# A change to a kernel

A Trainium2 kernel in raw Bass. Each change is traced through the code before it is run; then its result is given, and at the end why.

## The inputs

From the reference program:

~~~python
D_MODEL = 1024
BATCH = 1
SEQ = 128
DEPTH = 2
DEC_BATCH = 1
DEC_SEQ = 1024
PAST_LEN = 128
GRID_W = 64
N_RET_LAYERS = (DEPTH + 1) // 2
N_ATT_LAYERS = DEPTH // 2
HY_W = D_MODEL // 2
HY_EMB = 33
HY_BANDS = (HY_EMB - 1) // 2
HY_FF = 64
HY_TARGET = 1e-2
HY_FAST = 0.3
HY_SLOW = 1.5
RET_W = D_MODEL // 2
RET_HEADS = 4
RET_HEAD_DIM = RET_W // RET_HEADS
RET_CHUNK = 128
DIFF_HEADS = 8
DIFF_HEAD_DIM = D_MODEL // (2 * DIFF_HEADS)
Q_BLOCK = 128
ROPE_BASE = 10000.0
N_EXPERTS = 16
EC_FACTOR = 2
EXPERT_FF = 1024
EVEN_IN = 3 * HY_W + 4 * RET_W
EPS = 1e-6
kernel_name = "hyena_retnet_diffattn_ec_diffusion_step"
~~~

The reference program's inputs, by name, type and shape:

~~~text
x_prompt: float32 [1, 128, 1024]
x_sample: float32 [1, 1024, 1024]
state_ret: float32 [1, 1, 2, 4, 128, 128]
cache_k: float32 [1, 1, 128, 8, 128]
cache_v: float32 [1, 1, 128, 8, 128]
c: float32 [1, 1024]
c_ctx: float32 [1024]
w_mod: float32 [2, 1024, 6144]
b_mod: float32 [2, 6144]
norm1_g: float32 [2, 1024]
norm2_g: float32 [2, 1024]
w_in_even: float32 [1, 1024, 3584]
hy_short_w: float32 [1, 3, 1536]
hy_short_b: float32 [1, 1536]
hy_f1_w: float32 [1, 33, 64]
hy_f1_b: float32 [1, 64]
hy_freq1: float32 [1, 64]
hy_f2_w: float32 [1, 64, 64]
hy_f2_b: float32 [1, 64]
hy_freq2: float32 [1, 64]
hy_f3_w: float32 [1, 64, 2048]
hy_bias: float32 [1, 2, 512]
ret_decay: float32 [1, 2, 4]
w_out_even: float32 [1, 1024, 1024]
w_in_odd: float32 [1, 1024, 3072]
lam_q1: float32 [1, 64]
lam_k1: float32 [1, 64]
lam_q2: float32 [1, 64]
lam_k2: float32 [1, 64]
subln_g: float32 [1, 128]
w_out_odd: float32 [1, 1024, 1024]
moe_router: float32 [2, 1024, 16]
moe_wg: float32 [2, 16, 1024, 1024]
moe_wu: float32 [2, 16, 1024, 1024]
moe_wd: float32 [2, 16, 1024, 1024]
final_g: float32 [1024]
~~~

## The kernel

This version passes the check below. Parts that the changes do not touch are left out, as marked.

~~~python
from contextlib import ExitStack
import itertools
import math
import numpy as np
import concourse.bass as bass
from concourse import mybir
ALU = mybir.AluOpType
ACT = mybir.ActivationFunctionType
AX = mybir.AxisListType
F32 = mybir.dt.float32
I32 = mybir.dt.int32
U32 = mybir.dt.uint32
P = 128
# ... lines 14 to 20 left out
AH = 8
NE = 16
CAPL, CAPC = 2 * LAT // NE, 2 * CTX // NE
# ... lines 24 to 30 left out
def tables():
# ... lines 32 to 38 left out
    for name, f, sg in (("cos", np.cos, np.ones(512)), ("sin", np.sin, side)):
# ... lines 40 to 89 left out
def build(nc, a, out, tab):
    with ExitStack() as ctx:
        def sb(name, shape, dt=F32):
            return ctx.enter_context(nc.sbuf_tensor(name, shape, dt))
        made = {}
        shared = {"n10.": ("n.", 0), "n20.": ("n.", 1), "n11.": ("n.", 2), "n21.": ("n.", 3), "z.": ("n.", 4),
                  "o0.": ("o.", 0), "o1.": ("o.", 1), "e0.": ("e.", 0), "e1.": ("e.", 1),
                  "m0.": ("m.", 0), "m1.": ("m.", 1)}
        adds = {"n.ssq": T, "n.var": 3, "n.std": 3, "n.xn": T, "n.tA": T, "n.tD": T, "n.evA": T, "n.evD": T,
                "n.y": 0, "n.g": 0,
                "o.g": 4, "o.gev": 4, "o.mm": 2 * T, "o.x": 2 * T, "o.x_out": 16 * 8, "o.xn_out": 16 * 8,
                "m.big_free": 1,
                "e.tab": 64, "e.lg": 4, "e.lpart": 3, "e.sub": 1, "e.exp": 1, "e.aff": 1, "e.at": 3, "e.affT": 3,
                "e.aft_out": 16, "e.bc0": 7 * 16, "e.bc1": 8 * 16, "e.oh": NE, "e.ranked": NE, "e.ix": NE,
                "e.pe_ctx": 15, "e.act_ctx": 14, "e.dve_ctx": 4,
                "e.fr": NE, "e.frev": NE, "e.idx": NE, "e.xs0": 8 * 16, "e.xs1": 8 * 16, "e.ti": 2 * NE, "e.te": 2 * NE,
                "e.gu": 8 * NE, "e.sg": 8 * NE, "e.hid": 8 * NE, "e.d": 8 * NE, "e.dn": 8 * NE,
                "e.to": NE, "e.rows": NE, "e.added": 16 * NE, "e.scattered": NE}
        N_SPLIT = 6
        carried = {"e.cast": ("e.pe_ctx", 0), "e.cb": ("e.pe_ctx", 1), "e.cx": ("e.pe_ctx", 5), "e.c0": ("e.pe_ctx", 10),
                   "e.c1": ("e.pe_ctx", 11), "e.cm": ("e.pe_ctx", 13),
                   "e.cbev": ("e.act_ctx", 0), "e.cxev": ("e.act_ctx", 4), "e.c0ev": ("e.act_ctx", 9),
                   "e.c1ev": ("e.act_ctx", 12), "e.coh": ("e.dve_ctx", 0), "e.xctx": ("e.dve_ctx", 2),
                   "a.kt": ("r.kt", T), "a.s": ("r.stmm", 16), "a.t": ("r.sc", T), "a.pv": ("h.x", 8),
                   "a.ckT": ("r.ktev", T), "a.tev": ("r.oev", T), "a.e": ("h.vtev", 24), "h.xt": ("f.h3", 36), "h.cx": ("f.abs", 36), "h.cs": ("f.acc", 18), "f.f3w": ("f.ones", 1),
                   "h.Y": ("f.taps", 36), "h.uw": ("f.dftmm", 18), "h.yc": ("f.sum", 2), "h.xh": ("f.fold", 2),
                   "h.cxev": ("p.u", 12), "h.ycev": ("f.arg", 2), "h.yev": ("f.sin", 2), "h.u0b": ("f.hb", 16),
                   "t.w": ("f.spec", 18), "t.h": ("f.ones", 2), "t.acc": ("c.colT", 2), "a.cs": ("c.colT", 2 + 5 * N_SPLIT), "a.cnm": ("c.cols", 2), "a.ce": ("c.scond", 1), "a.ca": ("mod.zero", 1),
                   "a.ct": ("mod.rows", 24), "a.ctev": ("mod.rowev", 24), "a.cv_mm": ("mod.cols", 24),
                   "a.con": ("mod.colev", 24), "a.cvar": ("f.h12", 2), "a.cstd": ("r.da", 7),
                   "a.nm": ("r.sm", T), "a.a": ("r.qf", 8), "a.oev": ("r.on", T), "a.var": ("r.var", 1)}
        def common(name):
            head, _, tail = name.partition(".")
            pre, k = shared.get(head + ".", (head + ".", 0))
            name = pre + tail if _ else name
            base, off = carried.get(name, (name, 0))
            return base, off + (k * adds[base] if k else 0), name
        def s(name):
            name = common(name)[0]
            if name not in made:
                made[name] = ctx.enter_context(nc.semaphore(name))
            return made[name]
        ahead = {"e.dn": 1, "e.to": 1, "e.rows": 1, "e.hid": 1, "e.scattered": 1}
        def at(name, value):
            base, off, name = common(name)
            return s(base), value + off + ahead.get(name, 0)
        ring = sb("ring", [P, NS, U])
        hT = sb("hT", [P, DK * NT])
        yT = sb("yT", [P, DK * NT])
        big = sb("big", [P, 2 * T * D])
        misc = sb("misc", [P, 2048])
        ident = sb("ident_sb", [P, P])
        colA = sb("colA", [P, P])
        colB = sb("colB", [P, 80])
        modc = sb("modc", [P, 2, 48, 2])
        amul = sb("amul", [P, 2, 2, 8, 2])
        scond = sb("scond", [P, 8, 2])
# ... lines 147 to 157 left out
        ones = gstf[:, 0:P]
        gmv = gstf[:, 0:72].rearrange("p (j c) -> p j c", c=2)
        ps = ctx.enter_context(nc.psum_tensor("ps", [P, 8, 512], F32))
        def bank(b, n=1):
# ... lines 162 to 173 left out
        def w_units(w, cols):
            return [unit(w[:, c:c + 512].rearrange("(k p) n -> p k n", p=P)) for c in cols]
# ... lines 176 to 201 left out
        swap_unit = unit(None)
        ctx_unit = unit(None)
# ... lines 204 to 206 left out
        def slot(n):
            return ring[:, n % NS, :]
        def landed(eng, n, more=0):
            eng.wait_ge(*at(f"slot{n % NS}_landed", 16 * (n // NS + 1) + more))
        def free(ins, n):
            ins.then_inc(s(f"slot{n % NS}_free"), 1)
# ... lines 213 to 249 left out
        qfb = [yT[:, i:i + 1024].rearrange("p (d n) -> p d n", d=2) for i in (1024, 3072)]
        vdec = yT[:, 2048:3072].rearrange("p (d n) -> p d n", d=2)
        sctx = yT[:, 3072:4096].rearrange("p (d n) -> p d n", d=2)
        bnb = yT[:, 4096:4312].rearrange("p (j c) -> p j c", c=6)
        zT = [big[:, i * 4608:(i + 1) * 4608].rearrange("p (c t) -> p c t", c=4) for i in range(2)]
        vt = [hT[:, 4096:5248], hT[:, 2048:3200]] + [big[:, 13824 + 1152 * (i % 4):14976 + 1152 * (i % 4)] for i in range(2, 8)]
        yb = [big[:, 9216 + 2048 * i:11264 + 2048 * i] for i in range(2)]
        xe = yT[:, 2304:4352].rearrange("p (e f c) -> p e f c", e=4, f=2)
        spec = [hT[:, 2048 * i:2048 * i + 2048].rearrange("p (r f c) -> p r f c", r=4, f=2) for i in range(3)]
        wb = hT[:, 6144:8192].rearrange("p (e f c) -> p e f c", e=4, f=2)
        specc = hT[:, 8192:8704].rearrange("p (b f c) -> p b f c", b=2, f=2)
        xcev = hT[:, 8704:9216].rearrange("p (b f c) -> p b f c", b=2, f=2)
        hbrow = yT[:, 5760:6784].rearrange("p (l n) -> p l n", l=1)
        kctx = misc[:, :].rearrange("p (o f c) -> p o f c", o=2, f=2)
        grow = misc[:, :].rearrange("p (g d) -> p g d", g=2)
        kTa = big[:, 0:9216].rearrange("p (h t) -> p h t", h=AH)
        va = big[:, 9216:18432].rearrange("p (t d) -> p t d", t=T)
        qTa = yTv
        cosT = misc[:, 0:1024]
        sinT = misc[:, 1024:2048]
        eb = hT[:, 0:4608].rearrange("p (b m k) -> p b m k", b=2, m=2)
        aT = hT[:, 4608:5760]
        oh = hT[:, 5760:6784].rearrange("p (t d) -> p t d", t=8)
        cv = hT[:, 6912:7936]
        ohs = [misc[:, 0:1024].rearrange("p (t d) -> p t d", t=8), oh]
# ... lines 275 to 281 stand in the diff
        cxaT = slot(ctx_unit)[:, 2048:3072].rearrange("p (h q) -> p h q", h=AH)
        cxo = slot(ctx_unit)[:, 3072:4096].rearrange("p (h d) -> p h d", h=AH)
        cxnm = gstf[:, 96:112].rearrange("p (m h) -> p m h", m=2)
        cxsum = gstf[:, 112:128].rearrange("p (m h) -> p m h", m=2)
        cxinv = gstf[:, 128:144].rearrange("p (m h) -> p m h", m=2)
        cxssq, cxvar, cxstd, cxr = (gstf[:, 144 + 8 * i:152 + 8 * i] for i in range(4))
        ckrow = misc[:, 0:1024]
        xs = [big[:, i * D:(i + 1) * D] for i in range(2)]
        xsT = [big[:, 4096 + i * 1152:4096 + (i + 1) * 1152].rearrange("p (k c) -> p k c", k=8) for i in range(2)]
        hid = big[:, 6400:7552].rearrange("p (k c) -> p k c", k=8)
        sg = [big[:, 7552 + i * CAP:7552 + (i + 1) * CAP] for i in range(2)]
        orow = [big[:, 9216 + i * D:9216 + (i + 1) * D] for i in range(2)]
        bc = [big[:, 13312 + i * LAT:13312 + (i + 1) * LAT] for i in range(2)]
        xc = hT[:, 0:2048].rearrange("p (e k c) -> p e k c", e=NE, k=DK)
        oc = hT[:, 2048:4096].rearrange("p (d n) -> p d n", d=DK)
        octr = hT[:, 4096:6144].rearrange("p (g d) -> p g d", g=2)
        gc = hT[:, 6144:6400]
        gcT = hT[:, 6400:6656].rearrange("p (g n) -> p g n", g=2)
        ohc = hT[:, 6656:6912]
        cmp_ = hT[:, 6912:8448]
        cntc = hT[:, 8448:8480].rearrange("p (a e) -> p a e", a=2)
        rankc = hT[:, 8480:8496]
        aff = yT[:, 0:144].rearrange("p (t e) -> p t e", t=T)
        affm = yT[:, 144:288].rearrange("p (t e) -> p t e", t=T)
        affT = yT[0:NE, 512:512 + NT]
# ... lines 307 to 328 left out
        for i in range(2):
            start_plan += [("sine", i, 0), ("mod", next(mods), 0)]
        for o in range(2):
            for j in range(2 * T):
                start_plan.append(("tap", o, j))
                if j % 6 in (1, 5):
                    start_plan.append(("mod", next(mods), 0))
            start_plan.append(("sum", o, 0))
            for j in range(9):
                start_plan.append(("dft", o, j))
                if j % 4 < (3, 2)[o] and j < 8:
                    start_plan.append(("mod", next(mods), 0))
# ... lines 341 to 353 left out
        for p, sp_ in split.items():
            sp_["sums"] = [slot(n)[:, 2048 * i:2048 * i + 2048].rearrange("p (k t) -> p k t", k=4)
                           for n in held[p][:2] for i in range(2)]
        split["p."]["last_sum"] = [v.rearrange("p (k t) -> p k t", k=2) for v in split["p."]["last_sum"]]
        def quadrant(n, o, d):
            return slot(n).rearrange("p (k n) -> p k n", k=DK)[:, 4 * d:4 * d + 4, 256 * o:256 * o + 256]
# ... lines 360 to 369 left out
        steps = [(h, q) for h in range(AH) for q in range(8)]
# ... lines 371 to 393 left out
        def _(sp):
            def first(dst, src, name):
                sp.dma_start(dst, src).then_inc(s(name), 16)
            def load(n):
                src, ready = units[n]
                if n in held["p."][2:] + held["q."][2:]:
                    sp.sem_inc(s(f"slot{n % NS}_landed"), 16)
# ... lines 401 to 403 left out
                if n >= NS:
                    sp.wait_ge(*at(f"slot{n % NS}_free", n // NS))
                if src is None:
                    sp.sem_inc(s(f"slot{n % NS}_landed"), 16)
                    return
                dst = slot(n) if len(src.shape) == 2 else slot(n).rearrange("p (k n) -> p k n", k=src.shape[1])
                sp.dma_start(dst, src).then_inc(s(f"slot{n % NS}_landed"), 16)
            def experts(l):
                base = exp_units[l]
                def pair(i, last):
                    for ee in range(2):
                        for j in range(6):
                            n = base + 6 * ee + j
                            sp.wait_ge(*at(f"slot{n % NS}_free", n // NS + 3 * i))
                            sp.dma_start(slot(n).rearrange("p (k n) -> p k n", k=DK),
                                         expert_src(l, 2 * i + ee, j).rearrange("(k p) n -> p k n", p=P)
                                         ).then_inc(s(f"slot{n % NS}_landed"), 16)
# ... lines 421 to 450 left out
        def _(pool):
            def ld(dst, src, name):
                pool.dma_start(dst, src).then_inc(s(name), 16)
            pool.sem_inc(s("e.scattered"), ahead["e.scattered"])
            both = a["hy_f3_w"][0].rearrange("p (o d c) -> p o d c", o=2, d=2)
            for to in (slice(0, 64), slice(64, P)):
                ld(f3w[to], both[:, :, 0, :], "c.small")
                ld(f3b[to], both[:, :, 1, :], "c.small")
            ld(f1w[:, 64:P], a["hy_f1_w"][0], "c.small")
            ld(f2w[:, 64:P], a["hy_f2_w"][0], "c.small")
            for i, name in enumerate(("hy_f1_b", "hy_freq1", "hy_f2_b", "hy_freq2")):
                ld(fcol[64:P, i:i + 1], a[name][0].rearrange("(p o) -> p o", o=1), "c.small")
            ld(small[:, :], tab["small"], "c.small")
            ld(cdft[:, :, :], tab["ctx_dft"], "c.small")
            pool.wait_ge(*at("c.rows", 16 * 9))
            pool.wait_ge(*at("f.in", 16 * 7))
            ld(fwd_c, tab["fwd_cos"], "f.dft")
            ld(fwd_s, tab["fwd_sin"], "f.dft")
            pool.wait_ge(*at("f.sin", 2))
            ld(hbrow, a["hy_bias"].rearrange("l o c -> l (o c)").partition_broadcast(P), "f.hb")
            def load_x(src_l, src_c, tiles=range(T)):
                for t in tiles:
                    src = src_l[t * P:(t + 1) * P, :] if t < 8 else src_c
                    ld(X[:, t, :], src, f"x{t}.landed")
            for o in range(2):
                if o == 1:
                    load_x(a["x_sample"][0], a["x_prompt"][0], (8, 7, 6, 5))
                for u in range(4):
                    kt, f = u // 2, u % 2
                    pool.wait_ge(*at("f.spec", 9 * o + 2 * u + 2))
# ... lines 481 to 485 left out
                pool.wait_ge(*at("f.spec", 9 * (o + 1)))
# ... lines 487 to 491 left out
            ld(rtab, tab["decay"], "r.tab")
            ld(dk[:, 0:1, :], a["ret_decay"].rearrange("o d h -> o (d h)").partition_broadcast(P), "r.tab")
            for i, name in enumerate(("lam_q1", "lam_k1", "lam_q2", "lam_k2")):
                ld(lamv[:, i:i + 1, :], a[name].partition_broadcast(P), "r.tab")
# ... lines 496 to 502 left out
            for d, dst in ((0, sfwd), (1, sbwd[:, 7, :])):
                ld(dst.rearrange("p (h n) -> p h n", h=RH),
# ... lines 505 to 510 left out
            ld(zT[0][:, 0, :], ud[0], "h.u0")
            ld(zT[0][:, 1:4, :], ud[1:4].rearrange("c p t -> p c t"), "h.u0b")
            ld(zT[1], ud[4:8].rearrange("c p t -> p c t"), "h.u1")
            ld(kctx, kcd, "h.kctx")
            def hyena():
                ch = Chain(pool, "pool.chain")
                tt = nc.gpsimd.tensor_tensor
                def context(i):
# ... lines 519 to 533 left out
                    tt(gs_, gs_, t1, ALU.add).then_inc(s("h.cs"), 1)
                    pool.wait_ge(*at("h.cs", i + 1))
                context(0)
                for i in range(8):
                    if i < 7:
                        context(i + 1)
                    if 2 <= i < 6:
# ... lines 541 to 543 left out
                        ld(zT[1][:, i - 2, :], ud[8 + i - 2], "h.u2")
            hyena()
            def after_mixer(l):
# ... lines 547 to 549 left out
                for tiles in by_three:
# ... lines 551 to 555 left out
                    if tiles[0] == 6:
                        pool.wait_ge(*at(f"o{l}.mm", 18))
                        m = f"e{l}."
                        ld(rw.rearrange("p (k e) -> p k e", k=DK),
                           a["moe_router"][l].rearrange("(k p) e -> p k e", p=P), m + "tab")
                        ld(pick, tab["pick"], m + "tab")
                        ld(lower, tab["lower"], m + "tab")
                        ld(iota, tab["iota"], m + "tab")
# ... lines 564 to 595 left out
                    pool.indirect_dma_start(
                        out=xd, out_offset=bass.IndirectOffsetOnAxis(ap=idx[:, e % 2, 0:1], axis=0), in_=orow[e % 2],
                        in_offset=None, compute_op=ALU.add).then_inc(s(m + "added"), 16)
                    pool.wait_ge(*at(m + "added", 16 * e + 16))
                    pool.sem_inc(s(m + "scattered"), 1)
            after_mixer(0)
            experts(0)
            load_x(xd, None, range(8))
            pool.wait_ge(*at("e0.xctx", 2))
            pool.dma_start(xcd, X[:, 8, :]).then_inc(s("x8.stored"), 16)
            ld(misc[:, 0:2048].rearrange("p (a n) -> p a n", a=2), tab["rope"], "a.rope")
            def swap_halves(h):
                b = h % 2
                if h >= 2:
                    pool.wait_ge(*at("a.s", 2 * 8 * (h - 1)))
                for lo in (0, 64):
                    to, of = slice(lo, lo + 64), slice(64 - lo, 128 - lo)
                    ld(qTs[b][to, :], qTa[of, h, 0:LAT], f"a.sw{b}")
                    ld(kTs[b][to, :], kTa[of, h, 512:LAT], f"a.sw{b}")
            pool.wait_ge(*at("q.rope", 16))
            landed(pool, swap_unit)
            swap_halves(0)
            ld(ckrow, a["cache_k"][0, 0].rearrange("t h d -> t (h d)"), "a.ck")
            swap_halves(1)
            pool.wait_ge(*at("a.kctx", 2))
# ... lines 621 to 626 stand in the diff
            pool.wait_ge(*at("q.mm", mm_of("q.", len(odd_jobs) - 1)))
            ld(cv, a["cache_v"][0, 0].rearrange("t h d -> t (h d)"), "a.cv")
            def norm_head(ch, h):
                pool.wait_ge(*at("a.var", h + 1))
                x, y, w = gstf[:, 48:56], gstf[:, 60:68], gstf[:, 72:80]
                tt = nc.gpsimd.tensor_tensor
                ch(nc.gpsimd.tensor_scalar(y.bitcast(I32), y.bitcast(I32), -1.0, float(0x5f3759df), ALU.mult, ALU.add))
                for _ in range(4):
                    ch(tt(w, y, y, ALU.mult))
                    ch(tt(w, w, x, ALU.mult))
                    ch(nc.gpsimd.tensor_scalar(w, w, -0.5, 1.5, ALU.mult, ALU.add))
                    ch(tt(y, w, y, ALU.mult))
                r = y.rearrange("p (t o) -> p t o", o=1).to_broadcast([P, 8, P])
                tt(ohs[h % 2], ohs[h % 2], r, ALU.mult).then_inc(s("a.on"), 1)
                pool.wait_ge(*at("a.on", h + 1))
            roots = Chain(pool, "pool.roots")
            for h in range(2, AH):
                swap_halves(h)
                norm_head(roots, h - 2)
            norm_head(roots, AH - 2)
            pool.wait_ge(*at("m1.big_free", 1))
            pool.wait_ge(*at("x8.stored", 16))
            load_x(xd, xcd)
            norm_head(roots, AH - 1)
            after_mixer(1)
            experts(1)
            ld(misc[:, 0:1024].rearrange("p (o d) -> p o d", o=1),
# ... lines 654 to 662 left out
        def _(pe):
# ... lines 664 to 668 left out
            tr(ps[:, 0, 0:P], big[:, 0:P], ident[:, :]).then_inc(s("c.colT"), 1)
            tr(ps[:, 1, 0:73], big[0:73, P:2 * P], ident[0:73, 0:73]).then_inc(s("c.colT"), 1)
            pe.wait_ge(*at("c.cols", 2))
# ... lines 672 to 680 left out
            pe.wait_ge(*at("c.scond", 1))
            pe.wait_ge(*at("mod.zero", 1))
            sel = small[:, 12:14].rearrange("p (o c) -> p o c", o=1).to_broadcast([P, 48, 2])
            def mod_rows(n):
                landed(pe, mod_units[n])
                pe.wait_ge(*at("mod.rowev", n)) if n else None
                w = slot(mod_units[n]).rearrange("p (k n) -> p k n", k=DK)
                for k in range(DK):
                    g = k % 4
                    i = mm(ps[32 * g:32 * g + 2, 6, :], scond[:, k, :], w[:, k, :],
                           start=k < 4, stop=k >= 4, tile_position=(0, 32 * g))
                i.then_inc(s("mod.rows"), 1)
            def mod_cols(n):
                pe.wait_ge(*at("mod.rowev", n + 1))
                if n:
                    pe.wait_ge(*at("mod.colev", n))
                for j in range(4):
                    i = tr(ps[:, 7, P * j:P * j + P], mrow[n % 2][:, j * P:(j + 1) * P], ident[:, :])
                i.then_inc(s("mod.cols"), 1)
            def sums(o):
                pe.wait_ge(*at("f.acc", 9 * (o + 1)))
                for g in range(2):
                    i = mm(ps[:, 4 + g, :], ones, facc[:, g, :], start=True, stop=True)
                i.then_inc(s("f.sum"), 1)
            for kind, o, j in start_plan:
                if kind == "sine":
                    sine_layer(o)
                elif kind == "tap":
# ... lines 709 to 712 left out
                    if d == 0:
                        if j >= 4 or o:
                            pe.wait_ge(*at("f.taps", max(18 * o + j - 2, 18 * o)))
                        if o and j in (0, 2):
                            pe.wait_ge(*at("f.spec", 7 + j // 2))
                    rows = slice(64 * d, 64 * d + 64)
                    mm(ps[:, j % 4, :], h2T[rows, t * P:(t + 1) * P], f3w[rows, o, :],
                       start=True, stop=True, tile_position=(64 * d, 0)).then_inc(s("f.h3"), 1)
                elif kind == "mod":
# ... lines 722 to 724 left out
                elif kind == "dft":
# ... lines 726 to 733 left out
                    if j >= 3:
                        pe.wait_ge(*at("f.spec", 9 * o + j - 2))
# ... lines 736 to 765 left out
            def job(p, jobs, j):
                n, kind, c = jobs[j]
                landed(pe, n)
# ... lines 769 to 771 left out
                w = slot(n).rearrange("p (k n) -> p k n", k=DK)
# ... lines 773 to 781 left out
            def split_unit(p, u):
# ... lines 783 to 788 left out
                def released(g):
# ... lines 790 to 795 left out
                    else:
                        pe.wait_ge(*at("t.acc", 5 * (sp_["first"] + pu) + i - 1))
# ... lines 798 to 810 left out
                landed(pe, n)
                if u >= 2:
                    pe.wait_ge(*at(p + "ev", ev0 - 5))
                w = slot(n).rearrange("p (k n) -> p k n", k=DK)
# ... lines 815 to 828 left out
            def norm_project(p, groups, pj, jobs, per, behind={}):
# ... lines 830 to 853 left out
                pe.wait_ge(*at("t.acc", sums - 1))
                for k in range(plain + 4 * len(units_), len(jobs)):
                    if k == plain + 4 * len(units_) + 1:
                        pe.wait_ge(*at("t.acc", sums))
# ... lines 858 to 880 left out
            def forward(i):
                o = i // 4
                v = vt[i].rearrange("p (t c) -> p t c", t=T)
                landed(pe, hy_units[o][0])
                w = slot(hy_units[o][0]).rearrange("p (f t k) -> p f t k", f=2, t=8)
# ... lines 886 to 964 left out
            def hyena():
                def back(i):
                    o = i // 4
                    pe.wait_ge(*at("h.cs", i + 1))
# ... lines 969 to 972 left out
                    landed(pe, hy_units[o][3])
                    w = slot(hy_units[o][3]).rearrange("p (f k t) -> p f k t", f=2, k=2)
                    if i:
                        pe.wait_ge(*at("h.yev", i))
                    pe.wait_ge(*at("h.spec", i + 1))
                    g = spec[i % 3]
# ... lines 979 to 984 left out
                def give_back(name, n, count):
                    pe.wait_ge(*at(name, count))
                    pe.sem_inc(s(f"slot{n % NS}_free"), 1)
# ... lines 988 to 1014 left out
            def out_part(l, j, ks, first, last):
                n = (oute_units, outo_units)[l][j % 2]
                landed(pe, n)
                w = slot(n).rearrange("p (k n) -> p k n", k=DK)
# ... lines 1019 to 1023 left out
            def out_project(l, us):
                p = f"o{l}."
                for j in range(2 * T):
                    if j >= 4:
                        pe.wait_ge(*at(p + "x", j - 3))
                    out_part(l, j, range(DK) if j >= 4 else (range(4), (AH - 1,))[l], j >= 4, True)
                pe.wait_ge(*at(p + "mm", 2 * T))
                for n in us:
                    pe.sem_inc(s(f"slot{n % NS}_free"), 1)
                pe.wait_ge(*at(p + "x", 2 * T))
                pe.wait_ge(*at(p + "gev", 4))
            def experts(l):
# ... lines 1036 to 1038 left out
                for j in range(3):
                    for k in range(DK):
                        g, wide = k % 4, 32 if k < 4 else NE
                        i = mm(ps[32 * g:32 * g + wide, j, 0:384], rw[:, NE * k:NE * k + wide],
                               hTv[:, k, 384 * j:384 * (j + 1)], start=k < 4, stop=k >= 4, tile_position=(0, 32 * g))
# ... lines 1044 to 1066 left out
                def find(b):
                    for t in range(8):
                        g = t % 4
                        i = mm(ps[32 * g:32 * g + 2, 7, 0:P], tg[:, b, t, :], onehot[:, t, :],
                               start=t < 4, stop=t >= 4, tile_position=(0, 32 * g))
# ... lines 1072 to 1096 left out
                for e in range(NE):
                    b = e % 2
                    n0 = base + 6 * e
                    w = [slot(n0 + j).rearrange("p (k n) -> p k n", k=DK) for j in range(6)]
                    more = e + 1 < NE
                    for f in range(8):
                        ug, uu = n0 + 2 * (f // 4), n0 + 2 * (f // 4) + 1
                        if f % 4 == 0:
                            landed(pe, ug)
                            landed(pe, uu)
# ... lines 1107 to 1119 left out
                        if f == 7 and not more:
# ... lines 1121 to 1124 left out
                            i.then_inc(s(m + "c0"), 1)
# ... lines 1126 to 1139 left out
                    for d in range(8):
                        ud_ = n0 + 4 + d // 4
                        if d % 4 == 0:
                            landed(pe, ud_)
# ... lines 1144 to 1176 left out
            def context_scores():
                pe.wait_ge(*at("q.ev", ev_of("q.", T + 15)))
                for h in range(AH):
                    for m in range(2):
                        near = slice(64 * m, 64 * m + 64)
                        i = mm(ps[:, 1 + 3 * m + h // 4, (h % 4) * P:(h % 4 + 1) * P], qTa[near, h, LAT:NT],
                               kTa[near, h, LAT:NT], start=True, stop=True, tile_position=(64 * m, 0))
                i.then_inc(s("a.cs"), 1)
            def context_keys():
                for h in range(AH):
                    i = tr(ps[:, 6 + h // 4, (h % 4) * P:(h % 4 + 1) * P], kTa[:, h, LAT:NT], ident[:, :])
                i.then_inc(s("a.kt"), 1)
            def context_turn():
                landed(pe, ctx_unit)
                pe.wait_ge(*at("a.kctx", 2))
                pe.wait_ge(*at("a.ca", 1))
                for h in range(AH):
                    i = tr(ps[:, 6 + h // 4, (h % 4) * P:(h % 4 + 1) * P], cxe[:, 0, h, :], ident[:, :])
                i.then_inc(s("a.ct"), 1)
            def context_values():
                pe.wait_ge(*at("a.ctev", 2))
                pe.wait_ge(*at("q.ev", ev_of("q.", T + 16)))
                for h in range(AH):
                    i = mm(ps[:, 1 + h // 4, (h % 4) * P:(h % 4 + 1) * P], cxaT[:, h, :], va[:, 8, h * P:(h + 1) * P],
                           start=True, stop=True)
                i.then_inc(s("a.cv_mm"), 1)
            def cached_keys():
                pe.wait_ge(*at("a.ck", 16))
                for h in range(AH):
                    i = tr(ps[:, 4 + h // 4, (h % 4) * P:(h % 4 + 1) * P], ckrow[:, h * P:(h + 1) * P], ident[:, :])
                i.then_inc(s("a.kt"), 1)
            def context_out():
                pe.wait_ge(*at("a.con", 1))
                for h in range(AH):
# ... lines 1211 to 1217 stand in the diff
                    h, q = steps[n]
                    if n:
                        pe.wait_ge(*at("a.e", 2 * (n - 1) + m + 1))
# ... lines 1221 to 1233 stand in the diff
                        for t in range(min(nt, 8)):
                            if t == 4 and oev:
                                pe.wait_ge(*at("a.oev", oev))
                            i = tr(ps[:, 6 + t // 4, (t % 4) * P:(t % 4 + 1) * P], src(t), ident[:, :])
                            if t % 4 == 3 or t == nt - 1:
                                i.then_inc(s("a.t"), 1)
                    if ninth and nt == 9:
                        pe.wait_ge(*at("a.tev", before + 1))
                        tr(ps[:, 6, 0:P], src(8), ident[:, :]).then_inc(s("a.t"), 1)
                for n in range(2):
                    for m in range(2):
                        scores(n, m)
                done = 0
                for n, (h, q) in enumerate(steps):
                    nt = 9
                    if n + 2 < len(steps):
                        scores(n + 2, 0)
                    pe.wait_ge(*at("a.a", n + 1))
                    if n + 1 == len(steps):
                        pe.sem_inc(s(f"slot{swap_unit % NS}_free"), 1)
                    if n:
                        pe.wait_ge(*at("a.oev", n))
                    probs = lambda t: eb[:, n % 2, 0, t * P:(t + 1) * P]
                    turn(probs, done, nt, ninth=False)
                    if n + 2 < len(steps):
# ... lines 1259 to 1277 left out
                for j in range(4):
                    out_part(1, j, range(AH - 1), True, False)
# ... lines 1280 to 1282 left out
                pe.wait_ge(*at("a.on", AH))
                turn(lambda t: ohs[(AH - 1) % 2][:, t, :], done, 8)
                pe.wait_ge(*at("a.tev", head_tev[-1]))
            pe.wait_ge(*at("f.spec", 18))
            pe.wait_ge(*at("mod.colev", len(mod_units)))
# ... lines 1288 to 1301 left out
        def _(act):
            act.sem_inc(s("e.dn"), ahead["e.dn"])
            A = nc.scalar.activation
            def give_back(n):
                act.sem_inc(s(f"slot{n % NS}_free"), 1)
            act.wait_ge(*at("c.cols", 2))
            A(scond[:, :, :].rearrange("p k g -> p g k"), colB[:, 57:73].rearrange("p (g k) -> p g k", g=2),
              ACT.Silu).then_inc(s("c.scond"), 1)
            for kind, o, j in start_plan:
# ... lines 1311 to 1313 left out
                elif kind == "tap":
                    act.wait_ge(*at("f.taps", 18 * o + j + 1))
                    if T * o + j // 2 >= 2:
                        act.wait_ge(*at("f.acc", T * o + j // 2 - 1))
                    A(habs[(2 * T * o + j) % 4], FS[:, j // 2, j % 2, :], ACT.Abs).then_inc(s("f.abs"), 1)
                elif kind == "mod":
                    act.wait_ge(*at("mod.rows", o + 1))
                    give_back(mod_units[o])
                    if o >= 2:
                        act.wait_ge(*at("mod.cols", o - 1))
                    A(mrow[o % 2], ps[:, 6, :], ACT.Copy).then_inc(s("mod.rowev"), 1)
# ... lines 1325 to 1372 left out
            def even_job(j):
# ... lines 1374 to 1379 left out
                if j < 18 and j % 2 == 0:
                    i = A(vtok[:, t, :], ps[:, b, :], ACT.Copy)
                elif j < 18:
                    i = A(gtok[:, t, :], ps[:, b, :], ACT.Silu)
                else:
# ... lines 1385 to 1387 left out
                    i = A(raw[c % 2].rearrange("p (g t) -> p g t", g=3), three, ACT.Copy)
# ... lines 1389 to 1392 left out
            def odd_job(j):
# ... lines 1394 to 1400 left out
                A(va[:, t, u * 512:(u + 1) * 512], ps[:, b, :], ACT.Copy).then_inc(s("q.ev"), 1)
            def split_rows(p, u):
# ... lines 1403 to 1407 left out
                A(sp_["out"][u][:, :, LAT:NT], ps[:, 6 + u % 2, :].rearrange("p (c t) -> p c t", c=4), ACT.Copy, scale=sc
                  ).then_inc(s(p + "ev"), 1)
                for i, corners in enumerate((((0, 1), (1, 1)), ((1, 0), (0, 0)))):
                    b = pair(p, 7 * u + i)
                    act.wait_ge(*at(p + "mm", done + 2 + i))
                    for o, t in corners:
                        ins = A(corner(p, u, o, t), ps[:, b:b + 2, :], ACT.Copy, scale=sc)
# ... lines 1415 to 1421 left out
            def turned(i):
                for u, n in enumerate((512, 512, P)):
# ... lines 1424 to 1427 left out
                    A(vt[i][:, 512 * u:512 * u + n], ps[:, 6 + u % 2, 0:n], ACT.Copy).then_inc(s("h.vtev"), 1)
# ... lines 1429 to 1431 left out
            def upper_half(i):
# ... lines 1433 to 1435 left out
                A(yb[i % 2][:, 1024:2048].rearrange("p (r n) -> p r n", r=2), ps[:, 2:4, :], ACT.Copy
                  ).then_inc(s("h.xh"), 1)
            def context(i):
                act.wait_ge(*at("h.cx", i + 1))
                if i >= 2:
                    act.wait_ge(*at("h.cs", i - 1))
                A(xcev[:, i % 2], ps[:, 7, 0:2 * P].rearrange("p (f c) -> p f c", f=2), ACT.Copy).then_inc(s("h.cxev"), 1)
            def retention():
                for t in range(T):
                    act.wait_ge(*at("r.kt", t + 1))
                    A(ktok[:, t, :], ps[:, 6 + t % 2, :], ACT.Copy).then_inc(s("r.ktev"), 1)
                for c in range(T):
                    act.wait_ge(*at("r.o", c + 1))
                    act.wait_ge(*at("r.vd", min(9 + c + 1, 16)))
                    A(vtok[:, c, :], ps[:, 4 + c % 2, :], ACT.Copy).then_inc(s("r.oev"), 1)
# ... lines 1451 to 1454 left out
                for t in range(T):
                    act.wait_ge(*at("r.ot", t + 1))
                    A(yTv[:, 4:8, t * P:(t + 1) * P], ps[:, 6 + t % 2, :].rearrange("p (h n) -> p h n", h=RH),
                      ACT.Copy).then_inc(s("r.otev"), 1)
            def hyena():
                def convolved(i):
# ... lines 1461 to 1463 left out
                    A(dst[:, LAT:NT], ps[:, 6, 0:P], ACT.Copy).then_inc(s("h.ycev"), 1)
                    act.wait_ge(*at("h.y", i + 1))
                    A(dst[:, 0:LAT].rearrange("p (m r) -> p r m", r=4),
                      ps[:, 4:6, :].rearrange("p b (r m) -> p (b r) m", r=2), ACT.Copy).then_inc(s("h.yev"), 1)
# ... lines 1468 to 1470 left out
                for i in range(8):
# ... lines 1472 to 1474 left out
                    if i == 6:
                        act.wait_ge(*at("h.cs", 8))
                        gate_rows(0)
                    convolved(i)
            def gate_rows(l):
                for g in range(2):
                    for half in range(2):
                        act.wait_ge(*at(f"o{l}.g", 2 * g + half + 1))
                        A(grow[:, g, half * 512:(half + 1) * 512], ps[:, 4 + half if l else 7, :], ACT.Copy
                          ).then_inc(s(f"o{l}.gev"), 1)
            def experts(l):
                m = f"e{l}."
                base = exp_units[l]
                for j in range(3):
                    act.wait_ge(*at(m + "lg", j + 1))
                    A(lpart[:, 384 * j:384 * (j + 1)], ps[:, j, 0:384], ACT.Copy).then_inc(s(m + "lpart"), 1)
                act.wait_ge(*at(m + "sub", 1))
                A(affm, affm, ACT.Exp).then_inc(s(m + "exp"), 1)
                for g in range(3):
                    act.wait_ge(*at(m + "at", g + 1))
                    w = 512 if g < 2 else P
                    A(affT[:, 512 * g:512 * g + w], ps[0:NE, 1 + g, 0:w], ACT.Copy).then_inc(s(m + "affT"), 1)
                for g in range(4):
                    act.wait_ge(*at(m + "cb", g + 1))
                    A(ctxb[:, 4 * g:4 * g + 4, :], ps[:, g, :].rearrange("p (e n) -> p e n", e=4), ACT.Copy
                      ).then_inc(s(m + "cbev"), 1)
                def found_out(e):
                    act.wait_ge(*at(m + "fr", e + 1))
                    A(found_rows, ps[:, 7, 0:P], ACT.Copy).then_inc(s(m + "frev"), 1)
# ... lines 1504 to 1513 left out
                for e in range(NE):
# ... lines 1515 to 1528 left out
                    if e == NE - 1:
                        act.wait_ge(*at(m + "c0", 1))
                        A(gcT, ps[:, 7, 0:2 * P].rearrange("p (g n) -> p g n", g=2), ACT.Copy).then_inc(s(m + "c0ev"), 1)
                        for h in range(2):
                            A(octr[:, 0, 512 * h:512 * h + 512], ps[:, h, :], ACT.Copy).then_inc(s(m + "c0ev"), 1)
                    act.wait_ge(*at(m + "to", e))
                    for d in range(8):
                        act.wait_ge(*at(m + "d", 8 * e + d + 1))
                        if d % 4 == 3:
                            give_back(base + 6 * e + 4 + d // 4)
                        A(outT[:, d, :], ps[:, 3 + d % 2, 0:CAPL], ACT.Copy,
                          scale=modc[:, l, 40 + d, 0:1])
                        A(oc[:, d, CAPC * e:CAPC * e + CAPC], ps[:, 3 + d % 2, CAPL:CAP], ACT.Copy,
                          scale=modc[:, l, 40 + d, 1:2]).then_inc(s(m + "dn"), 1)
                for h in range(2):
                    act.wait_ge(*at(m + "c1", h + 1))
                    A(octr[:, 1, 512 * h:512 * h + 512], ps[:, h, :], ACT.Copy).then_inc(s(m + "c1ev"), 1)
            def context_exps():
                landed(act, ctx_unit)
                act.wait_ge(*at("a.cnm", 2))
                for m in range(2):
                    for h in range(AH):
                        i = A(cxe[:, m, h, :], ps[:, 1 + 3 * m + h // 4, (h % 4) * P:(h % 4 + 1) * P], ACT.Exp,
                              bias=cxnm[:, m, h:h + 1], accum_out=cxsum[:, m, h:h + 1])
                i.then_inc(s("a.ce"), 1)
            def context_turned():
                act.wait_ge(*at("a.ct", 1))
                for g in range(2):
                    A(cxaT[:, 4 * g:4 * g + 4, :], ps[:, 6 + g, :].rearrange("p (h n) -> p h n", h=4), ACT.Copy
                      ).then_inc(s("a.ctev"), 1)
            def kept_keys():
                act.wait_ge(*at("a.kt", 1))
                for g in range(2):
                    A(kcrow[:, g * 512:(g + 1) * 512], ps[:, 6 + g, :], ACT.Copy).then_inc(s("a.kctx"), 1)
# ... lines 1563 to 1571 stand in the diff
            def context_out():
                act.wait_ge(*at("a.ct", 2))
                for g in range(2):
                    A(yTv[:, 4 * g:4 * g + 4, LAT:NT], ps[:, 6 + g, :].rearrange("p (h n) -> p h n", h=4), ACT.Copy,
                      scale=lamc[:, 6:7]).then_inc(s("a.ctev"), 1)
            def attention():
                def exps(n):
                    h, q = steps[n]
                    w = NT
                    if n >= 2:
                        act.wait_ge(*at("a.tev", tev_of[n - 2]))
                    for m in range(2):
                        act.wait_ge(*at("a.nm", 2 * n + m + 1))
                        c = (n % 4) * 8
                        A(eb[:, n % 2, m, 0:w], bank(3 * m, 3)[:, 0:w], ACT.Exp,
                          bias=gstf[:, c + 2 + m:c + 3 + m], accum_out=gstf[:, c + 4 + m:c + 5 + m]
                          ).then_inc(s("a.e"), 1)
                def evacuate(dst, before, nt, **kw):
                    for g in range((nt + 3) // 4):
                        w = min(512, nt * P - 512 * g)
                        act.wait_ge(*at("a.t", before + g + 1))
                        A(dst(512 * g, w), ps[:, 6 + g % 2, 0:w], ACT.Copy, **kw).then_inc(s("a.tev"), 1)
                exps(0)
                exps(1)
                done = 0
# ... lines 1597 to 1607 left out
                evacuate(lambda o, w: yTv[:, AH - 1, o:o + w], done, 8, scale=lamc[:, 6:7])
            act.wait_ge(*at("f.dftmm", 18))
            norm("n10.", 0, 0, lambda t: at(f"x{t}.landed", 16), at_first, even_rows)
# ... lines 1611 to 1620 left out
            norm("n11.", 1, 0, lambda t: at(f"x{t}.landed", 48) if t < 8 else at("e0.xctx", 2),
# ... lines 1622 to 1635 left out
            norm("z.", None, 0, lambda t: at(f"x{t}.landed", 80) if t < 8 else at("e1.xctx", 2))
        @block.vector
        def _(dve):
# ... lines 1639 to 1643 left out
            ms(ones, 1.0).then_inc(s("f.ones"), 1)
            ms(ps[:, 6, :], 0.0).then_inc(s("mod.zero"), 1)
            dve.wait_ge(*at("c.colT", 2))
            cp(colA[:, :], ps[:, 0, 0:P]).then_inc(s("c.cols"), 1)
            cp(colB[:, 0:73], ps[:, 1, 0:73]).then_inc(s("c.cols"), 1)
# ... lines 1649 to 1662 left out
            def add_taps(o, t):
# ... lines 1664 to 1668 left out
                tt(facc[:, g, :], h0, facc[:, g, :], ALU.add).then_inc(s("f.acc"), 1)
                dve.wait_ge(*at("f.acc", k + 1))
# ... lines 1671 to 1674 left out
            def mod_columns(n):
                l, u = n // 12, n % 12
                dve.wait_ge(*at("mod.cols", n + 1))
# ... lines 1678 to 1680 left out
                tt(modc[:, l, 4 * u:4 * u + 4, :], tmp16[:, 0:4, :], bm.to_broadcast([P, 4, 2]), ALU.add
                   ).then_inc(s("mod.colev"), 1)
# ... lines 1683 to 1687 left out
            def in_order():
                late = None
                for step in start_plan:
# ... lines 1691 to 1697 left out
                    if step[0] == "mod" and late:
# ... lines 1699 to 1701 left out
            for kind, o, j in in_order():
# ... lines 1703 to 1706 left out
                elif kind == "mod":
# ... lines 1708 to 1722 left out
                else:
# ... lines 1724 to 1727 left out
                    if j == 8:
# ... lines 1729 to 1733 left out
                        tt(fstagec[:, 0, :], fstagec[:, 0, :], hb, ALU.add).then_inc(s("f.spec"), 1)
                        dve.wait_ge(*at("f.spec", 9 * o + 9))
# ... lines 1736 to 1739 left out
                    if j % 2 == 0:
# ... lines 1741 to 1744 left out
                        tt(edif, ftmp[:, 0, :], ftmp[:, 1, :], ALU.subtract).then_inc(s("f.spec"), 1)
                    else:
# ... lines 1747 to 1752 left out
                        i.then_inc(s("f.spec"), 1)
                    dve.wait_ge(*at("f.spec", 9 * o + j + 1))
            mod_columns(len(mod_units) - 1)
            dve.wait_ge(*at("mod.colev", len(mod_units)))
# ... lines 1757 to 1808 left out
            def split_sums(p, n1, u, fill):
# ... lines 1810 to 1813 left out
                def add(i, corners):
# ... lines 1815 to 1819 left out
                    ins.then_inc(s("t.acc"), 1)
                    dve.wait_ge(*at("t.acc", 5 * before + i - 1))
                if u == 0:
                    dve.wait_ge(*at(n1 + "evA", T))
                    dve.wait_ge(*at(n1 + "evD", T))
                    for m in held[p][:2]:
                        landed(dve, m)
# ... lines 1827 to 1881 left out
            def short_conv():
                for c in range(12):
# ... lines 1884 to 1889 left out
                    for lo, hi in ((0, LAT), (LAT, NT)):
                        i = stt(u[:, lo + 1:hi], r[:, lo:hi - 1], w[0], u[:, lo + 1:hi], ALU.mult, ALU.add)
                    ch(i)
                    for lo, hi in ((0, LAT), (LAT, NT)):
                        i = stt(u[:, lo:hi - 1], r[:, lo + 1:hi], w[2], u[:, lo:hi - 1], ALU.mult, ALU.add)
# ... lines 1895 to 1969 left out
            def hyena():
                dve.wait_ge(*at("r.sctx_out", 32))
                def item(i):
# ... lines 1973 to 1985 left out
                    landed(dve, n)
                    K = slot(n).rearrange("p (k e f c) -> p k e f c", k=2, e=4, f=2)[:, i % 2]
# ... lines 1988 to 1994 left out
                    if i % 2:
                        dve.sem_inc(s(f"slot{n % NS}_free"), 1)
# ... lines 1997 to 2008 left out
                def sums(i):
                    y2, g = yb[i % 2].rearrange("p (g e f c) -> p g e f c", g=2, e=2, f=2), spec[i % 3]
# ... lines 2011 to 2021 left out
                    tt(g[:, 3, 1], wb[:, 2, 1], wb[:, 3, 0], ALU.subtract).then_inc(s("h.spec"), 1)
                    dve.wait_ge(*at("h.spec", i + 1))
# ... lines 2024 to 2030 left out
            def out_project(l):
                p = f"o{l}."
                dve.wait_ge(*at(p + "gev", 4))
                for t in range(T):
                    g = int(t == 8)
                    dve.wait_ge(*at(f"x{t}.landed", 16 * (2 + 2 * l if t < 8 else 2 + l)))
# ... lines 2037 to 2043 left out
            def experts(l):
# ... lines 2045 to 2084 left out
                def context_ranks(g):
                    e0, n = ctx_groups[g]
                    es = slice(e0, e0 + n)
                    cols = slice(e0 * CAPC, (e0 + n) * CAPC)
# ... lines 2089 to 2091 left out
                    oh3 = ohc[:, cols].rearrange("p (e c) -> p e c", e=n)
# ... lines 2093 to 2100 left out
                    tt(gc[:, cols].rearrange("p (e c) -> p e c", e=n), oh3, to_all(mine, CAPC), ALU.mult
# ... lines 2102 to 2167 left out
            def context_attention():
                landed(dve, ctx_unit)
                dve.wait_ge(*at("a.cs", 1))
                for m in range(2):
                    nc.vector.tensor_reduce(cxnm[:, m, :], ps[:, 1 + 3 * m:3 + 3 * m, :].rearrange("p b (h k) -> p (b h) k", h=4),
                                            AX.X, ALU.max, negate=True).then_inc(s("a.cnm"), 1)
                dve.wait_ge(*at("a.ce", 1))
# ... lines 2175 to 2177 left out
                for h in range(AH):
                    i = stt(cxe[:, 0, h, :], cxe[:, 1, h, :], cxr[:, h:h + 1], cxe[:, 0, h, :], ALU.mult, ALU.add)
                i.then_inc(s("a.ca"), 1)
                dve.wait_ge(*at("a.ca", 1))
                dve.wait_ge(*at("a.cv_mm", 1))
                dve.wait_ge(*at("a.kctx_out", 16))
                for h in range(AH):
                    i = ts(cxo[:, h, :], ps[:, 1 + h // 4, (h % 4) * P:(h % 4 + 1) * P], cxinv[:, 0, h:h + 1], None, ALU.mult)
                ch(i)
                for h in range(AH):
# ... lines 2188 to 2192 left out
                tt(cxo, cxo, cxr.rearrange("p (h o) -> p h o", o=1).to_broadcast([P, AH, P]), ALU.mult
                   ).then_inc(s("a.con"), 1)
            def attention():
# ... lines 2196 to 2237 left out
                dve.wait_ge(*at("a.on", AH))
# ... lines 2239 to 2265 left out
_OUTS = [(1, CTX, D), (1, LAT, D), (1, 1, 2, RH, P, P), (1, 1, CTX, AH, P), (1, 1, CTX, AH, P)]
# ... lines 2267 to 2281 left out
~~~

## The check

Each version is built for the chip and then run in the instruction-level simulator with its race detector on. The run must end, and the outputs must be finite and agree with the reference within bounds. A version can fail by a data race, a semaphore race, a deadlock, NaN or inf, wrong values, a read of memory that it has not written, or a refusal by the build. The simulator fills memory that was never written with NaN and refuses most reads of bytes that still belong to an earlier tile. The race detector takes semaphore waits and drains, with what follows from them, as order. Queue order serves between TensorE's matmuls and transposes, except in the row-tile case below; on another engine it does not order a compute instruction's write after an earlier compute instruction's read, whatever the distance. It also counts as data races, when nothing orders them, two engines on one PSUM bank and 32-partition quadrant, reads included; two matmuls from different row tiles of one tiling mode into one bank and quadrant; and two Pool instructions in which different Q7 cores both read or both write the same 16 partitions, the cores being counted from each operand's start partition. A wait on an engine's compute instruction covers its earlier compute instructions. Most reads of SBUF or PSUM bytes last written under another tensor's name are refused, padding included.

## Change 1, to the kernel above

~~~diff
--- before.py
+++ after.py
@@ -275,7 +275,8 @@
         swap = slot(swap_unit)[:, 0:3072].rearrange("p (b n) -> p b n", b=2)
         kTs = [swap[:, b, 0:512] for b in range(2)]
         qTs = [swap[:, b, 512:1536] for b in range(2)]
-        ckT = slot(swap_unit)[:, 3072:4096].rearrange("p (h t) -> p h t", h=AH)
+        ckT, ckTs = (slot(swap_unit)[:, 3072 + 512 * i:3584 + 512 * i].rearrange("p (h t) -> p h t", h=AH) for i in range(2))
+        ckother = slot(ctx_unit)[:, 0:512].rearrange("p (h t) -> p h t", h=AH)
         junk2 = hT[:, 6784:6912]
         cxe = slot(ctx_unit)[:, 0:2048].rearrange("p (m h k) -> p m h k", m=2, h=AH)
         kcrow = slot(ctx_unit)[:, 3072:4096]
@@ -621,6 +622,10 @@
             pool.dma_start(out[3][0, 0].rearrange("t h d -> t (h d)"), kcrow).then_inc(s("a.kctx_out"), 16)
             pool.wait_ge(*at("q.ev", ev_of("q.", T + 16)))
             pool.dma_start(out[4][0, 0].rearrange("t h d -> t (h d)"), va[:, 8, :]).then_inc(s("out"), 16)
+            pool.wait_ge(*at("a.ckT", 2))
+            for lo in (0, 64):
+                ld(ckTs[lo:lo + 64], ckother[64 - lo:128 - lo], "a.ck")
+            pool.wait_ge(*at("a.ck", 48))
             pool.wait_ge(*at("a.kctx_out", 16))
             pool.wait_ge(*at("a.ctev", 4))
             pool.sem_inc(s(f"slot{ctx_unit % NS}_free"), 1)
@@ -1211,7 +1216,7 @@
                     i = tr(ps[:, 6 + h // 4, (h % 4) * P:(h % 4 + 1) * P], cxo[:, h, :], ident[:, :])
                 i.then_inc(s("a.ct"), 1)
             def attention():
-                pe.wait_ge(*at("a.ckT", 2))
+                pe.wait_ge(*at("a.ck", 48))
                 pe.wait_ge(*at("a.ctev", 4))
                 pe.wait_ge(*at("q.rope", 16))
                 def scores(n, m):
@@ -1221,13 +1226,14 @@
                     pe.wait_ge(*at(f"a.sw{h % 2}", 64 * (h // 2 + 1)))
                     near, far = slice(64 * m, 64 * m + 64), slice(64 - 64 * m, 128 - 64 * m)
                     own, other = qTa[near, h, q * P:(q + 1) * P], qTs[h % 2][far, q * P:(q + 1) * P]
+                    mm(ps[:, 3 * m + 2, 0:64], own, ckT[near, h, :], start=True, stop=True, tile_position=(64 * m, 0))
                     for c in (0, 256):
+                        mm(ps[:, 3 * m + 1, c:c + 256], other, kTs[h % 2][far, c:c + 256],
+                           start=True, stop=True, tile_position=(64 - 64 * m, 0))
                         mm(ps[:, 3 * m, c:c + 256], own, kTa[near, h, c:c + 256],
                            start=True, stop=True, tile_position=(64 * m, 0))
-                        mm(ps[:, 3 * m + 1, c:c + 256], other, kTs[h % 2][far, c:c + 256],
-                           start=True, stop=True, tile_position=(64 - 64 * m, 0))
-                    mm(ps[:, 3 * m + 2, 0:P], own, ckT[near, h, :],
-                       start=True, stop=True, tile_position=(64 * m, 0)).then_inc(s("a.s"), 1)
+                    mm(ps[:, 3 * m + 2, 64:P], other, ckTs[far, h, :],
+                       start=True, stop=True, tile_position=(64 - 64 * m, 0)).then_inc(s("a.s"), 1)
                 def turn(src, before, nt, first=True, ninth=True, oev=None):
                     if first:
                         pe.wait_ge(*at("a.tev", before))
@@ -1563,9 +1569,11 @@
             def cached_keys():
                 act.wait_ge(*at("a.kt", 2))
                 landed(act, swap_unit)
+                landed(act, ctx_unit)
                 for g in range(2):
-                    A(ckT[:, 4 * g:4 * g + 4, :], ps[:, 4 + g, :].rearrange("p (h n) -> p h n", h=4), ACT.Copy
-                      ).then_inc(s("a.ckT"), 1)
+                    keys = ps[:, 4 + g, :].rearrange("p (h n) -> p h n", h=4)
+                    A(ckT[:, 4 * g:4 * g + 4, :], keys[:, :, 0:64], ACT.Copy)
+                    A(ckother[:, 4 * g:4 * g + 4, :], keys[:, :, 64:P], ACT.Copy).then_inc(s("a.ckT"), 1)
             def context_root():
                 act.wait_ge(*at("a.cvar", 1))
                 A(cxstd, cxvar, ACT.Sqrt).then_inc(s("a.cstd"), 1)
~~~

### Trace

1. The hunks, in order.
- Hunk 1: `ckT` shrinks to columns 3072:3584 of the swap slot, shape [128, 8, 64]. `ckTs` takes 3584:4096, and `ckother` takes columns 0:512 of the ctx slot.
- Hunk 2: Pool waits `a.ckT` 2, issues two loads that swap partition halves (counted on `a.ck`), and waits 48 before giving back the ctx slot.
- Hunk 3: PE `attention` waits `a.ck` 48 instead of `a.ckT` 2.
- Hunk 4: `scores` writes bank 3m+2 with two matmuls, columns 0:64 from tile (64m, 0) and 64:128 from tile (64-64m, 0). The matmuls into banks 3m and 3m+1 change order.
- Hunk 5: ACT `cached_keys` also waits for the ctx slot, and makes four copies, two of them carrying the increment.

2. Sizes and overlap in the swap slot. `swap` covers 0:3072. For i=0 the generator gives 3072:3584, and for i=1 it gives 3584:4096. 512 columns over 8 heads is 64 each, so `ckT[near, h, :]` is [64, 64]. A slot used as 0:4096 elsewhere holds both. Nothing overlaps, and no allocation grows.

3. Does `ckother` destroy live data? Columns 0:512 are `cxe[:, 0, 0:4, :]`. ACT writes those in `context_exps`, DVE rewrites them up to `a.ca`, and PE reads them in `context_turn`, which ends in `a.ct` 1. ACT `context_turned` waits `a.ct` 1. If ACT calls `cached_keys` after `context_turned`, the new write is ordered behind the PE read and, through `a.ca`, behind DVE. The ACT and PE call lists are left out (parts of 1611 to 1635 and 1288 to 1301), so this order can be neither confirmed nor denied. `kcrow` at 3072:4096, `cxaT` at 2048:3072 and `cxo` at 3072:4096 do not touch 0:512.

4. ACT's copies. `keys` is a PSUM view [128, 4, 128] of bank 4+g. The slices 0:64 and 64:128 have shape [128, 4, 64], the same as their destinations. ScalarE may read PSUM and write SBUF. Per g the first copy has no increment, and the second raises `a.ckT`. The total is still 2, and by the check's rule a wait on an engine's compute instruction covers its earlier compute ones. `a.ckT` is carried as `("r.ktev", T)`, and two more increments are still all it receives, so the offset stands.

5. The two new loads. For lo=0, `ckTs[0:64]` comes from `ckother[64:128]`. For lo=64, `ckTs[64:128]` comes from `ckother[0:64]`. Both sides are [64, 8, 64] with dim 0 as partitions. Each reads ACT's bytes after `a.ckT` 2. The pair writes disjoint partitions.

6. Could `a.ck` be met by the wrong increments? The `ckrow` load gives 16. PE `cached_keys` waits 16, then raises `a.kt`; ACT waits `a.kt` 2, then raises `a.ckT` to 2; only then does Pool issue the next two. The value 16 can only come from the first load, and 48 needs all three complete. That closes the semaphore suspicion.

7. Does Pool's new wait make a cycle? Pool stops at `a.ckT` 2. The `ckrow` load, `swap_halves(1)`, the key output `a.kctx_out` and the value output were issued earlier on Pool. DVE's `wait_ge(*at("a.kctx_out", 16))`, which lies on the way to `a.con` and ACT `context_out`, is therefore not behind the new wait. PE's `attention` needs `a.ck` 48, which needs only ACT and PE `cached_keys`, and these come before attention. The `cv` load now comes later, but no printed line before PE's `attention` reads `cv`. No cycle appears in the printed lines.

8. Slot release. Pool waits `a.ck` 48 before `pool.sem_inc(s(f"slot{ctx_unit % NS}_free"), 1)`, so both reads of `ckother` are finished. PE gives back the swap slot at the final step after `a.a` for that step, which follows the score exponentials. `ckTs` has no later reader.

9. Are the values right? Take h=0, q=0, m=0: near=0:64, far=64:128. `own` is `qTa[0:64, 0, 0:128]` and `other` is `qTs[0][64:128, 0:128]`, which `swap_halves` copied from `qTa[0:64]`. `ckTs[64:128]` was copied from `ckother[0:64]`, so it holds map 0's keys 64..127. The last matmul gives the right scores in columns 64:128. For m=1 the roles mirror. Its `start=True` clears written-bits of the bank, not data, so columns 0:64 keep their finished values. The operands share partitions 64:128, which matches row tile 64.

10. Which row tiles write each bank in `scores(0, 0)`? In issue order:
- bank 2, columns 0:64, row tile 0
- bank 1, columns 0:256, row tile 64
- bank 0, columns 0:256, row tile 0
- bank 1, columns 256:512, row tile 64
- bank 0, columns 256:512, row tile 0
- bank 2, columns 64:128, row tile 64, `a.s` +1

Before the change bank 2 took a single matmul from row tile 0, so every bank in a call had one row tile. Now bank 2 takes row tile 0 and then row tile 64. Both outputs have 128 columns of stationary data and land on partitions 0:128, so all four quadrants are shared.

11. Does anything order the first and the sixth? Is there a wait in between? The waits of `scores` (`a.e` and `a.sw`) stand ahead of the first. From there to `.then_inc(s("a.s"), 1)` PE issues only matmuls. None of the first five matmuls has an increment, so no wait could cover the first before the sixth. The four matmuls between belong to other banks and are no semaphore or drain. Disjoint columns do not help: the Trainium skill's PSUM page says two TensorE writes from different row tiles of one tiling mode into one bank and quadrant raise the collision error, and that software has to synchronise them. Both are 64-row tiles, the same mode.

12. Does PE's in-order completion rescue it? The Trainium skill's TensorE page reports matmuls starting and completing in program order, and the four 256-column streams give a long interval. The check, however, accepts PE queue order "except in the row-tile case below", and these two are that case: different row tiles of one tiling mode into one bank and quadrant. The distance looks like an attempt to keep them apart in time, but it supplies no semaphore order.

13. Middle and last trips. `scores(n, 1)` puts row tile 64 first and row tile 0 last into bank 5. With n=31 and n=63 the pair recurs on banks 2 and 5. Across calls, `a.e` 2(n-1)+m+1 orders the reuse, since ACT read banks 3m..3m+2 after step n-1's `a.s`. Only the pair inside a call is open.

14. Weighing. The swap-slot layout, counts, shapes and swapped values close. The reuse of `cxe` space depends on unprinted call order. The pair of row tiles in bank 3m+2 has nothing between its members, on every schedule, starting with the first `scores(0, 0)`. The forecast is a data race on that PSUM bank. The remaining doubt is whether the detector lets the intervening matmuls separate the two.

Verdict before the run: it fails with a data race (chance of passing: 19 in 100).

### Result

The version failed with a data race.

~~~text
PsumBankConflict: PSUM bank conflict (core 0): PE WRITE(ps) and the earlier PE WRITE(ps) both use PSUM bank 2, partitions 0-31, and nothing orders them: the earlier instruction is PE instruction #6303 and engine PE is only synchronized with PE instructions through #6302. PSUM collision: two Tensor Engine matmuls from different row tiles (stationary operands at SBUF partitions 0 and 64, tiling mode 64x128) write the same PSUM bank quadrant (partitions 0-127 and 0-127) without ordering. The PE array runs different row tiles of one tiling mode concurrently; on trn2 this is NRT error 1004 (PSUM_COLLISION) at 4 or more fp32 columns per matmul and silently wrong sums at 1-2 columns.
Prior Instruction I-9231 :  PE Matmult wait:S[a.sw0]>=64 out=[dt.float32@ps_set+1024:[[4096, 128], [1, 64]]] in=[dt.float32@ring_set+7168:[[16384, 64], [1, 64]], dt.float32@yT_set:[[9216, 64], [1, 128]]] start_tensor_calc=True stop_tensor_calc=True tile_size=(64, 128) tile_position=(0, 0) 
Current Instruction I-9236 :  PE Matmult out=[dt.float32@ps_set+1088:[[4096, 128], [1, 64]]] in=[dt.float32@ring_set+1056256:[[16384, 64], [1, 64]], dt.float32@ring_set+1053184:[[16384, 64], [1, 128]]] start_tensor_calc=True stop_tensor_calc=True tile_size=(64, 128) tile_position=(64, 0)  update:S[r.stmm]++1
~~~

## Trying a fix

Steps 10 and 11 found it: I-9231 is `own` times `ckT`, 64 columns at ps+1024 from row tile 0. I-9236 is `other` times `ckTs` at ps+1088 from row tile 64. PE is synchronised only through #6302, so #6303 stays open. The repair needs a completion wait; `mod.cols` receives only PE increments.

~~~diff
--- before.py
+++ after.py
@@ -116,5 +116,5 @@
                    "h.cxev": ("p.u", 12), "h.ycev": ("f.arg", 2), "h.yev": ("f.sin", 2), "h.u0b": ("f.hb", 16),
                    "t.w": ("f.spec", 18), "t.h": ("f.ones", 2), "t.acc": ("c.colT", 2), "a.cs": ("c.colT", 2 + 5 * N_SPLIT), "a.cnm": ("c.cols", 2), "a.ce": ("c.scond", 1), "a.ca": ("mod.zero", 1),
-                   "a.ct": ("mod.rows", 24), "a.ctev": ("mod.rowev", 24), "a.cv_mm": ("mod.cols", 24),
+                   "a.ct": ("mod.rows", 24), "a.ctev": ("mod.rowev", 24), "a.cv_mm": ("mod.cols", 24), "a.half": ("mod.cols", 25),
                    "a.con": ("mod.colev", 24), "a.cvar": ("f.h12", 2), "a.cstd": ("r.da", 7),
                    "a.nm": ("r.sm", T), "a.a": ("r.qf", 8), "a.oev": ("r.on", T), "a.var": ("r.var", 1)}
@@ -1227,5 +1227,6 @@
                     near, far = slice(64 * m, 64 * m + 64), slice(64 - 64 * m, 128 - 64 * m)
                     own, other = qTa[near, h, q * P:(q + 1) * P], qTs[h % 2][far, q * P:(q + 1) * P]
-                    mm(ps[:, 3 * m + 2, 0:64], own, ckT[near, h, :], start=True, stop=True, tile_position=(64 * m, 0))
+                    mm(ps[:, 3 * m + 2, 0:64], own, ckT[near, h, :], start=True, stop=True,
+                       tile_position=(64 * m, 0)).then_inc(s("a.half"), 1)
                     for c in (0, 256):
                         mm(ps[:, 3 * m + 1, c:c + 256], other, kTs[h % 2][far, c:c + 256],
@@ -1233,4 +1234,5 @@
                         mm(ps[:, 3 * m, c:c + 256], own, kTa[near, h, c:c + 256],
                            start=True, stop=True, tile_position=(64 * m, 0))
+                    pe.wait_ge(*at("a.half", 2 * n + m + 1))
                     mm(ps[:, 3 * m + 2, 64:P], other, ckTs[far, h, :],
                        start=True, stop=True, tile_position=(64 - 64 * m, 0)).then_inc(s("a.s"), 1)
~~~

Each call's first matmul now raises `a.half`, and its last waits for that count, which orders banks 2 and 5 on every step. `mod.cols` holds 24 plus one `a.cv_mm` before attention, so offset 25 fits, and `a.ctev` 4 puts the new increments after DVE's wait. No semaphore is added. The risks are the call order of `scores` in left-out lines, likely alternating m, and a later fault in attention that the race hid. Chance of passing: 85 in 100.

The patched version passed the check.

The pass bears out the missing completion order. The patch cures the fault: PE now waits for the first matmul's own increment. The change stays whole; the last matmul gives up being issued before the first completes. That `mod.cols` "receives only PE increments" and stands at 25 before attention was likely, since some of its lines are left out; the pass agrees. The patched version was not run on a chip.

## Why change 1 failed

The deciding rule is the check's: queue order serves TensorE's matmuls and transposes except for two matmuls from different row tiles of one tiling mode into one bank and quadrant. The Trainium skill's PSUM page states the same hazard. Before the change this bank took one matmul per call, hence one row tile.

The chip hazard is real for overlapping writes. Whether this pair would overlap there, behind four 256-column matmuls that start and complete in program order, is not run and unclear.

The trace in hindsight. The forecast was right, by the right cause. Steps 10 and 11 decided it.

Step 7 is false in "which needs only ACT and PE `cached_keys`". Pool issues the two loads behind its own earlier waits too, among them `a.kctx` 2 and `q.ev` at `T + 16`.

Step 3 rested on left-out call order and said so. Step 8 leaned on unprinted code for what `a.a` follows.

The result settles step 14's doubt: intervening matmuls in other banks give no order to the detector. The patched version keeps the `ckother` reuse and Pool's new wait, so in the simulator neither fails.

To carry over. When a change lets matmuls from different row tiles of one tiling mode write the same PSUM bank and quadrant, look for a semaphore wait or a drain that orders them. Disjoint columns and matmuls to other banks in between do not count as order for the checker.
